# A change to a kernel

A Trainium2 kernel in raw Bass. Each change is traced through the code before it is run; then its result is given, and at the end why.

## The inputs

From the reference program:

~~~python
D_MODEL = 1024
BATCH = 1
SEQ = 1024
DEPTH = 1
D_MIX = D_MODEL
D_RWKV = D_MIX // 2
D_CONV = D_MIX - D_RWKV
HEAD_DIM = 64
N_RWKV_HEADS = D_RWKV // HEAD_DIM
N_CONV_GROUPS = D_CONV // HEAD_DIM
W_LORA = 32
A_LORA = 32
V_LORA = 32
G_LORA = 96
CONV_WIDTH = 31
FFN_CONV_WIDTH = 3
D_FF = 2816
GLU_COLS = 2 * D_CONV
RWKV_COLS = 3 * D_RWKV + W_LORA + A_LORA + G_LORA
COLS_FIRST = GLU_COLS + RWKV_COLS
COLS_REST = COLS_FIRST + V_LORA
RMS_EPS = 1e-6
LN_EPS = 1e-5
GN_EPS = 64e-5
CHUNK = 64
N_META = 16
PAD = CHUNK - N_META
A_KDIM = 128
A_HEADS = D_MODEL // A_KDIM
A_FDIM = A_HEADS * A_KDIM
A_WIDTH = D_MODEL // 2
A_VDIM = A_WIDTH // A_HEADS
POOL_WINDOWS = (2, 4, 8, 16)
B_GROUPS = 4
B_WIDTH = D_MODEL // 2
B_GDIM = B_WIDTH // B_GROUPS
N_BRANCH = 2
SPLITS = (A_FDIM, 2 * A_FDIM, 2 * A_FDIM + A_WIDTH, 2 * A_FDIM + 2 * A_WIDTH,
          2 * A_FDIM + 2 * A_WIDTH + B_WIDTH, 2 * A_FDIM + 2 * A_WIDTH + B_WIDTH + D_MODEL)
CONV_W = 3
EPS = 1e-6
def setup_inputs(seed=0):
    out = dict(first_inputs(seed))
    for name, value in second_inputs(seed + 1).items():
        if name != "x":
            out[name + "_2"] = value
    return out
def setup_inputs(seed=0):
    import zlib
    import numpy as np
    out = dict(_drawn_inputs(seed))
    spreads = {}
    factors = {'decay_up': 3.453,
     'lnx_b': 8.0,
     'cconv_b': 4.359,
     'cln_b': 8.0,
     'ffn_conv_b': 6.46,
     'meta_tokens_2': 4.113,
     'lb_logits_2': 3.359,
     'norm1_g_2': 2.817,
     'b_f_2': 8.0,
     'head_norm_g_2': 5.998,
     'conv_b_2': 64.0,
     'pool_scale_2': 2.812,
     'norm2_g_2': 8.0}
    for name, (base, spread) in spreads.items():
        noise = np.random.default_rng([zlib.crc32(name.encode()), seed]).standard_normal(out[name].shape)
        drawn = base * np.exp(spread * noise) if base else spread * noise
        out[name] = __import__('jax').numpy.asarray(drawn.astype(out[name].dtype))
    for name, factor in factors.items():
        out[name] = (out[name] * factor).astype(out[name].dtype)
    return out
~~~

## The kernel

This version passes the check below. Parts that the changes do not touch are left out, as marked.

~~~python
import itertools
from collections import namedtuple
from contextlib import ExitStack
import concourse.bass as bass
from concourse import mybir
import numpy as np
ALU = mybir.AluOpType
ACT = mybir.ActivationFunctionType
AX = mybir.AxisListType
F32 = mybir.dt.float32
F32R = mybir.dt.float32r
P = 128
T = 1024
D = 1024
KD = D // P
NT = T // P
META = 16
T2 = T + META
# ... lines 19 to 21 left out
THIRD = -(-T2 // 6) * 2
THIRDS = [(0, THIRD), (THIRD, THIRD), (2 * THIRD, T2 - 2 * THIRD)]
BY_TILES = [(0, META + 3 * P), (META + 3 * P, 3 * P), (META + 6 * P, 2 * P)]
H = 8
# ... lines 26 to 28 left out
PAIRS = H // 2
# ... lines 30 to 39 left out
def param_rows():
    pieces, first, row = [], {}, 0
    for name, rows in PARAMS:
        first[name] = row
# ... lines 44 to 50 left out
PIECES, FIRST, ROWS = param_rows()
# ... lines 52 to 71 left out
    at, first = 0, {}
    for name, a in out.items():
        first[name] = (at, a.shape[1])
        at += a.shape[1]
    return np.ascontiguousarray(np.concatenate(list(out.values()), axis=1).astype(np.float32)), first
CONSTS, CONST_AT = shape_constants()
class Made:
    def __init__(self, sem, names):
        self.sem, self.names, self.before, self.turn, self.next = sem, list(names), list(names), len(names), 0
    def order(self, names):
        self.before, self.names = self.names, list(names)
# ... lines 83 to 110 left out
LOW = 3584
WOUT_SMALL = 17920
class Scope:
# ... lines 114 to 123 left out
        first = -(-self.at // 128) * 128 if dt == F32R else -(-self.at // 32) * 32
        self.at = first + 4 * int(np.prod(shape[1:]))
        return self.nc.alloc_sbuf_tensor_at(f"{self.tag}_{name}", shape, dt, offset=first)
    def ps(self, name, shape, dt=F32):
        return self.ctx.enter_context(self.nc.psum_tensor(f"{self.tag}_{name}", shape, dt))
    def sem(self, name):
        handle = self.nc.alloc_semaphore(f"{self.tag}_{name}")
        self.used.append(handle)
        return handle
    def block(self):
        return self.ctx.enter_context(self.nc.Block())
def clear_semaphores(nc):
    nc.clear_and_free_semaphores(Scope.used)
    Scope.used = []
# ... lines 138 to 144 stand in the diff
Branch = namedtuple("Branch", "raw w_hi w_lo gates oa ob")
Mixed = namedtuple("Mixed", "o_lo_ready w_lo_ready product_ready gated mix_lo_ready")
EarlyWout = namedtuple("EarlyWout", "w raw w_hi w_lo hi lo sources")
FirstWout = namedtuple("FirstWout", "first_hi")
FirstUp = namedtuple("FirstUp", "first_load second_load first_hi first_lo first_dense second_dense early_hi early_lo "
# ... lines 150 to 176 left out
def first_norm(nc, ins, consts, table, ident, turned, x_src, gain, hi, lo, col_mu, col_landed, following):
    with Scope(nc, "norm1", at=TOKENS1) as s:
# ... lines 179 to 195 left out
        def sync(sp):
            def load_x(i):
                sp.dma_start(x[:, i, :], x_src[:, i, :]).then_inc(x_landed[i], 16)
            load_x(0)
            sp.dma_start(ident[:], const_of(consts, "ident")).then_inc(ident_landed, 16)
# ... lines 201 to 243 left out
        def vector(dve):
# ... lines 245 to 250 left out
            def split(i):
                dve.wait_ge(hi_ready, i + 1)
                nc.vector.tensor_tensor(lo[:, :, columns(i)], turned[i % 2][:], hi[:, :, columns(i)].bitcast(F32),
                                        ALU.subtract).then_inc(lo_ready, 1)
# ... lines 255 to 268 left out
            nc.vector.tensor_copy(table[:, 0:ROWS], row_bank.rearrange("p a b -> p (a b)")[:, 0:ROWS]).then_inc(
# ... lines 270 to 296 left out
class Stream:
    def __init__(self, s, projected, spare):
        self.raw = s.sb("w_raw", [P, KD, P])
        self.spare = spare.sb("w_raw_spare", [P, KD, P])
        self.hi = s.sb("w_hi", [P, 2, KD, P], F32R)
        self.lo = s.sb("w_lo", [P, 2, KD, P], F32R)
# ... lines 303 to 310 left out
    def load(self, sp, n, slot, src, first=False):
# ... lines 312 to 322 left out
    def split_lo(self, eng, tensor_tensor, n, slot, m=P):
        eng.wait_ge(self.hi_ready, n + 1)
        tensor_tensor(self.lo[:, slot, :, 0:m], self.raw_of(n, m),
                                self.hi[:, slot, :, 0:m], ALU.subtract).then_inc(self.lo_ready, 1)
# ... lines 327 to 334 left out
def first_projections(nc, ins, table, col_mu, col_landed, hi, lo, c, rkv, low, conv, projected, quarter0):
# ... lines 336 to 338 left out
    order = [("low", 0, 64), ("low", 1, 96)] + [("rkv", n, P) for n in (4, 5, 6, 7, 0, 1, 2, 3, 8, 9, 10, 11)]
    steps = GLU + len(order)
    between = [15, 14, 14, 6] + [6, 6, 7, 6, 6, 5, 6, 7, 6, 0, 6, 6, 5, 0]
    with Scope(nc, "proj1", at=WEIGHTS1) as s:
# ... lines 343 to 360 left out
        def first_load(sp, n):
            st.load(sp, n, n, source(n), first=True)
        def first_hi(act, n):
# ... lines 364 to 392 left out
        def scalar(act):
# ... lines 394 to 406 left out
            def seed(f):
                act.wait_ge(st.psum_free, 2 * f + 2)
                column, bias = FIRST["cconv_w"] + f, FIRST["cconv_b"] + f
                nc.scalar.activation(conv[:, f, :], c[:, f, 0:T], ACT.Identity, scale=table[:, column:column + 1],
                                     bias=table[:, bias:bias + 1]).then_inc(projected.seeded, 1)
# ... lines 412 to 467 left out
def first_taps(nc, dve, table, c, conv, projected):
    todo = iter([(f, t) for f in range(4) for t in range(min(f, 1), CONVW)])
    def taps(n):
        for f, t in itertools.islice(todo, n):
            column = FIRST["cconv_w"] + 4 * t + f
            if t == 0:
                bias = FIRST["cconv_b"] + f
                nc.vector.tensor_scalar(conv[:, f, :], c[:, f, 0:T], table[:, column:column + 1],
                                        table[:, bias:bias + 1], ALU.mult, ALU.add).then_inc(projected.tapped, 1)
# ... lines 477 to 483 left out
RAWS = 3
EARLY = 4
# ... lines 486 to 506 left out
    order = [(n, 0) for n in ADMIT] + [("lba0", 0), ("lba1", 0)]
# ... lines 508 to 523 left out
def early_wout_buffers(nc, w, hi, lo, rkv, conv):
    def at(offset, name, dt=F32R):
        return Scope(nc, "wout1", at=offset).sb(name, [P, D], dt)
    raw = [at(offset, f"raw{e}", F32) for e, offset in enumerate(WOUT1_SLOTS[2 * EARLY:])]
    places = [(WOUT1_SLOTS[2 * n], WOUT1_SLOTS[2 * n + 1]) for n in range(EARLY)]
    places += [(WOUT1_LATE[2 * n], WOUT1_LATE[2 * n + 1]) for n in range(KD - EARLY)]
    w_hi, w_lo = ([at(place[part], f"{name}{k}") for k, place in zip(WOUT1_ORDER, places)]
                  for part, name in enumerate(("w_hi", "w_lo")))
    return EarlyWout(w, raw, w_hi, w_lo, hi, lo, [t[:, f, :] for t in (rkv, conv) for f in range(4)])
def recurrence1(nc, ins, consts, table, ident, rkv, low, c, conv, projected, wout):
    place = quarter_pieces()
    CONSTS_LANDED = 16 * 8
    with Scope(nc, "rec1") as s:
# ... lines 537 to 555 left out
        slots = [WEIGHTS1 + n * KD * P * 4 for n in range(7)]
        lba, xt, lm1, xx, lm0, kk, tt = (at(slots[n]).sb(name, shape) for n, (name, shape) in enumerate((
# ... lines 558 to 608 left out
        def eight(name, q, b):
            tile, row = walked[name]
# ... lines 611 to 639 left out
        def bank(name, q):
# ... lines 641 to 649 left out
        def load(sp):
# ... lines 651 to 654 left out
            for name, tile in masks.items():
                sp.dma_start(tile[:], const_of(consts, name)).then_inc(consts_landed, 16)
            for n, name in enumerate(("before", "upto")):
                sp.dma_start(both[:, n, :], const_of(consts, name)).then_inc(consts_landed, 16)
            for name, tile in (("chunk_run", run_mask0), ("expand", expand0)):
                sp.dma_start(tile[:], const_of(consts, name)).then_inc(consts_landed, 16)
# ... lines 661 to 1240 left out
        def tensor_pieces(pe):
# ... lines 1242 to 1266 left out
            def spread(h, q):
# ... lines 1268 to 1396 left out
            def key_spread(q):
# ... lines 1398 to 1400 left out
                outs = [start_piece(f"kkx{h}", q) for h in range(2)]
# ... lines 1402 to 1586 left out
def project_and_norm(nc, tag, w, hi, lo, x, ident, gain, x_src, following, post_gain=None, x_dst=None,
# ... lines 1588 to 1591 left out
    order = WOUT1_ORDER if early else list(range(KD))
    done = EARLY if early else 0
    with Scope(nc, tag, at=WOUT1_REST if early else STAGE) as s:
        if mixed:
            w_hi, w_lo = ([Scope(nc, tag, at=at).sb(f"{n}{k}", [P, D], F32R)[:] for k, at in enumerate(places)]
                          for n, places in (("w_hi", WOUT2_HI), ("w_lo", WOUT2_LO)))
            raws = Scope(nc, tag, at=WOUT2_RAW)
            raw = [raws.sb(f"raw{e}", [P, D]) for e in range(RAWS)]
            normed = Scope(nc, tag, at=WOUT2_NORMED).sb("normed", [P, 2, D])
            s.at = WOUT2_REST
        else:
            w_hi, w_lo = ([t[order.index(k)][:] for k in range(KD)] for t in (early.w_hi, early.w_lo))
            raw = early.raw
# ... lines 1605 to 1641 left out
        def bank(n):
# ... lines 1643 to 1651 left out
        def first_hi(act):
# ... lines 1653 to 1727 left out
                    pe.wait_ge(following.summed_sem, following.summed(tile_at[summed_tile], "T2"))
# ... lines 1729 to 1864 left out
            following.token_sums(dve, 6, turned_of(tiles - 2), ("T2",))
# ... lines 1866 to 1869 left out
def feed_forward(nc, tag, ins, table, ident, hi, lo, f, second, post_gain, out_dst, x_src=None, gain=None, meta_src=None,
# ... lines 1871 to 1900 left out
    with Scope(nc, tag, at=STAGE if second else STAGE1) as s:
# ... lines 1902 to 1921 left out
        slots = [(w03[0][:, 0], w03[1][:, 0]), (w12[0][:, 0], w12[1][:, 0]), (w12[0][:, 1], w12[1][:, 1]),
# ... lines 1923 to 1929 left out
        row = T2P if second else T
# ... lines 1931 to 1964 left out
        tail = Scope(nc, tag, at=t_at + 4 * D)
# ... lines 1966 to 1970 left out
        tail = Scope(nc, tag, at=LOW)
# ... lines 1972 to 2031 left out
        def first_load(sp):
# ... lines 2033 to 2102 left out
        def plain_split_lo(pool, n):
# ... lines 2104 to 2107 left out
            w, raw = plain_operands(n)
# ... lines 2109 to 2166 left out
        def gpsimd(pool):
            tt = nc.gpsimd.tensor_tensor
# ... lines 2169 to 2256 left out
        def dense(pe, n):
            if second:
                o, first, columns = plain_pieces(0)[min(n, 2)]
                late = columns - P
                piece = (o, first, columns) if n < 2 else (o[:, 0:late], first, late) if n == 2 else (
                    o[:, late:columns], first + late, P)
            else:
                at, columns = ((0, 512), (512, 256), (768, 128), (896, 128))[n]
                piece = (out[0][:, at // 512, at % 512:at % 512 + columns], c0 + at, columns)
            return plain_product(0, [piece])
        def first_dense(pe):
# ... lines 2268 to 2270 left out
        def second_dense(pe):
# ... lines 2272 to 2274 left out
        def tensor(pe):
# ... lines 2276 to 2379 left out
            dense(pe, 3).then_inc(plain_up, 1)
# ... lines 2381 to 2419 left out
        def plain_split_hi(act, n):
# ... lines 2421 to 2424 left out
            w, raw = plain_operands(n)
            nc.scalar.activation(w[0][:], raw[:], ACT.Copy).then_inc(plain_hi, 1)
        def first_hi(act):
            plain_split_hi(act, 0)
        def scalar(act):
# ... lines 2430 to 2432 left out
            def statistics(n, src, scratch, col, sums_sem, std_sem):
                m = src.shape[0]
                activation(scratch, src, ACT.Square, accum_out=sums[0:m, col:col + 1]).then_inc(sums_sem, 1)
# ... lines 2436 to 2627 left out
        def vector(dve):
# ... lines 2629 to 2655 left out
            def split_tile(n):
                dve.wait_ge(hi_ready, n + 1)
                cols = new_columns(n)
                vec.tensor_tensor(new_lo[:, :, cols], turned[(n + 1) % 2][:, :, 0:new_rows(n)], new_hi[:, :, cols].bitcast(F32),
                                  ALU.subtract).then_inc(lo_ready, 1)
# ... lines 2661 to 2692 left out
            def plain_hidden_lo(g):
                dve.wait_ge(plain_hid_hi, g + 1)
                vec.tensor_tensor(hid_lo[:, g % 2, :], staged, hid_hi[:, g % 2, :].bitcast(F32), ALU.subtract).then_inc(
# ... lines 2696 to 2805 left out
            vec.tensor_tensor(hid20[1][:, 1, :], staged, hid20[1][:, 0, :].bitcast(F32), ALU.subtract).then_inc(
# ... lines 2807 to 2839 left out
FULL2 = T2 // P
TAIL2 = T2 - FULL2 * P
LEVELS2 = 7
UNITS = 4
# ... lines 2844 to 2860 left out
    first = 3 * len(FIRST_BLOCKS) + 3 * u + sum(s < u for s in LONGER)
    return list(range(first, first + 3 + (u in LONGER)))
def columns_of_piece(p):
    return BY_TILES[p] if p < 3 else THIRDS[p % 3]
def mixer_pieces():
    order = []
    for n in range(len(FIRST_BLOCKS)):
        order += [("dense", 3 * n + b) for b in range(3)]
        if 2 <= n < 6:
            order += [(f"mapped{b}", n - 2) for b in range(3)]
    for u in range(H * UNITS):
        dense = pieces_of_slot(u)
        spreads = [(f"spread{b}", u // 8 - 1) for b in range(3)] if u % 8 == 1 and u > 8 else []
        order += [("dense", dense[0])] + spreads[0:1]
        if u % 8 == 0:
            order += [(f"vt{b}", u // 8) for b in range(3)]
        order += [("kt", u), ("dense", dense[1])] + spreads[1:2]
        if u and u % 8 == 0:
# ... lines 2879 to 2886 stand in the diff
    w = ins["w_in_2"][0]
    place = mixer_pieces()
    slots = H * UNITS
    tail_pieces = range(pieces_of_slot(slots)[0], 3 * CHUNKS2)
    def piece(block, b):
        return 3 * BLOCKS2.index(block) + b
    with Scope(nc, "mix2", at=STAGE) as s:
        slot = Scope(nc, "mix2", at=SLOT)
        raw = slot.sb("raw", [P, KD, P])
# ... lines 2896 to 2901 left out
        w_hi = [h.sb(f"w_hi{e}", [P, KD, P], F32R) for e, h in enumerate((slot, s))]
        w_lo = [h.sb(f"w_lo{e}", [P, KD, P], F32R) for e, h in enumerate((slot, s))]
# ... lines 2904 to 2926 left out
        sums, part = (carve(1, T2)[:, 0, :] for _ in range(2))
        assert s.at <= SLOT
        sc = s.ps("sc", [P, 2, 512])
        out = s.ps("out", [P, 2, 512])
        e = s.ps("e", [P, BANKS, 512])
        upd = s.ps("upd", [P, 512])
# ... lines 2933 to 2938 left out
        pool_step, diff_ready = s.sem("pool_step"), s.sem("diff_ready")
        f_ready, total_ready, tree_ready, qa_ready, kl_ready = (
            s.sem(n) for n in ("f_ready", "total_ready", "tree_ready", "qa_ready", "kl_ready"))
        sc_ready, masked, paired, added, out_ready, upd_ready, state_ready, o_ready = (
# ... lines 2943 to 2948 stand in the diff
            return P if i < FULL2 else TAIL2
        def tiles_of(u):
            g = u % UNITS
            return [2 * g, 2 * g + 1] + ([FULL2] if g == UNITS - 1 else [])
# ... lines 2953 to 2957 left out
        def number(u, i):
            return (u // UNITS) * TILES2 + i
# ... lines 2960 to 2979 left out
        def bank(name, n):
# ... lines 2981 to 2989 left out
        def await_block_taken(eng, blk):
            for b in (1, 2):
                await_taken(eng, "dense", piece(blk, b))
        def load_raw(sp, n):
            blk = BLOCKS2[n]
            sp.dma_start(raw[:], w[:, blk * P:(blk + 1) * P].rearrange("(k p) m -> p k m", p=P)).then_inc(raw_landed, 16)
        def first_load(sp):
            load_raw(sp, 0)
        def sync(sp):
            for n in range(1, CHUNKS2):
                sp.wait_ge(lo_ready, n)
                load_raw(sp, n)
                if n == 1:
                    sp.wait_ge(join.x_ready, NT)
                    sp.dma_start(rate[:], const_of(consts, "pool_rate")).then_inc(consts_landed, 16)
                    sp.dma_start(w_pool[:], ins["w_pool_2"][0].rearrange("g c d -> c g d")).then_inc(consts_landed, 16)
                    sp.dma_start(masks[:, 1, :], const_of(consts, "eye")).then_inc(consts_landed, 16)
                    sp.dma_start(masks[:, 2:8, :].rearrange("p a b -> p (a b)"), const_of(consts, "levels")).then_inc(
                        consts_landed, 16)
                    sp.dma_start(window[:], const_of(consts, "head_window")).then_inc(consts_landed, 16)
                    sp.dma_start(expand[:], const_of(consts, "expand")).then_inc(consts_landed, 16)
# ... lines 3011 to 3014 left out
        def gpsimd(pool):
            tt = nc.gpsimd.tensor_tensor
            def weight_lo(n):
                pool.wait_ge(hi_ready, n + 1)
                tt(w_lo[n % 2][:], raw[:], w_hi[n % 2][:], ALU.subtract).then_inc(lo_ready, 1)
            def decay_totals(u):
                for l in range(TOTALS):
# ... lines 3022 to 3026 left out
                    tt(total(u, l + 1), whole[:, :, 0], whole[:, :, 1], ALU.mult).then_inc(total_ready, 1)
# ... lines 3028 to 3035 left out
            for u in range(slots):
                if u + 1 < slots:
                    decay_totals(u + 1)
                for p in pieces_of_slot(u):
                    weight_lo_by(p)
# ... lines 3041 to 3047 stand in the diff
                await_piece(act, "dense", 3 * (n - 2) + 2)
                await_piece(act, "dense", 3 * (n - 2) + 1)
            nc.scalar.activation(w_hi[n % 2][:], raw[:], ACT.Copy).then_inc(hi_ready, 1)
        def first_hi(act):
            weight_hi(act, 0)
        def scalar(act):
            activation = nc.scalar.activation
            def evacuate(p):
                blk, (c, m) = BLOCKS2[p // 3], columns_of_piece(p)
                await_piece(act, "dense", p)
                src = bank("dense", p)[:, 0:m]
                if blk >= GS:
# ... lines 3060 to 3062 left out
                    activation(ev[:, store % 2, 0:m], src, ACT.Copy).then_inc(taken("dense", p), 1)
                    await_taken(act, "dense", p)
                    act.dma_start(proj[:, blk - GS, c:c + m], ev[:, store % 2, 0:m]).then_inc(stored[store % 2], 16)
                else:
# ... lines 3067 to 3077 left out
                    elif blk >= FS:
# ... lines 3079 to 3082 left out
                        if h >= 3 and h % 2:
                            await_piece(act, "sum", h // 2 - 1)
# ... lines 3085 to 3091 left out
                    activation(dst[:, c:c + m], src, ACT.Copy).then_inc(taken("dense", p), 1)
# ... lines 3093 to 3100 left out
            def activate_gate(j):
                await_block_taken(act, OS + j)
                activation(oa[:, j, :], oa[:, j, :], ACT.Silu).then_inc(og_active, 1)
# ... lines 3104 to 3114 left out
            def keys_turned(u):
# ... lines 3116 to 3118 left out
                activation(kt[:, u % 2], bank("kt", u)[:, 0:2 * P].rearrange("p (i b) -> p i b", b=P), ACT.Copy).then_inc(
# ... lines 3120 to 3127 left out
            def result(u):
# ... lines 3129 to 3132 left out
                act.wait_ge(out_ready, number(u, tiles_of(u)[-1]) + 1)
                activation(o[hp, (u // 8) % 2, cols_of(u)], out[hp, u % 2, 0:width(u)], ACT.Copy).then_inc(o_ready, 1)
            def squares(j):
                act.wait_ge(o_ready, 8 * (j + 1))
# ... lines 3137 to 3139 left out
            def deviation(j):
                await_piece(act, "sum", j)
# ... lines 3142 to 3146 left out
                last.then_inc(taken("sum", j), 1)
            def branch_weight():
                act.wait_ge(branch_landed, 32)
                activation(branch.w_hi[0][:], branch.raw[0][:], ACT.Copy).then_inc(branch_w_ready, 1)
            def split_ob(k):
                activation(branch.ob[0][:, k, :], ob[:, k, :], ACT.Copy).then_inc(ob_hi_ready, 1)
# ... lines 3153 to 3163 left out
            for u in range(slots):
                dense = pieces_of_slot(u)
# ... lines 3166 to 3173 left out
                evacuate(dense[1])
# ... lines 3175 to 3179 left out
                for p in dense[2:]:
                    evacuate(p)
            evacuate(tail_pieces[0])
            evacuate(tail_pieces[1])
            result(slots - 1)
            squares(PAIRS - 1)
            evacuate(tail_pieces[2])
# ... lines 3187 to 3195 stand in the diff
            for b in range(2):
                act.wait_ge(stored[b], 16 * 24)
        def vector(dve):
            vec = nc.vector
# ... lines 3200 to 3204 left out
            def windows(g):
# ... lines 3206 to 3209 left out
                src, dst, other = p, sums, part
# ... lines 3211 to 3219 left out
                vec.scalar_tensor_tensor(diff[:, g % 2, :], src, 1.0 / 2 ** (g + 1), p, ALU.mult,
                                         ALU.subtract).then_inc(diff_ready, 1)
# ... lines 3222 to 3252 left out
            def whole_tiles(u):
# ... lines 3254 to 3264 left out
                if u >= 3:
                    dve.wait_ge(out_ready, number(u - 3, tiles_of(u - 3)[-1]) + 1)
# ... lines 3267 to 3272 left out
            def mask(u, i):
# ... lines 3274 to 3280 left out
                vec.tensor_tensor(mk[g % 2][0:n, 1 + at.start:1 + at.stop, 0:m], src[:, at, 0:m], masks[0:n, at, 0:m],
                                  ALU.mult).then_inc(masked, 1)
                dve.wait_ge(masked, g + 1)
# ... lines 3284 to 3308 left out
            def inverse(j):
                await_taken(dve, "sum", j)
                if j:
                    for b in (1, 2):
                        await_piece(dve, f"spread{b}", j - 1)
                vec.reciprocal(inv[:], std[:]).then_inc(inv_ready, 1)
            def finish(j, b):
                hg = table[:, FIRST["head_norm_g_2"] + j:FIRST["head_norm_g_2"] + j + 1]
                dve.wait_ge(og_active, j + 1)
                cs = slice(3 * b * GROUP, min(3 * (b + 1) * GROUP, T2))
                await_piece(dve, f"spread{b}", j)
                vec.scalar_tensor_tensor(o[:, j % 2, cs], bank(f"spread{b}", j)[:, 0:cs.stop - cs.start], hg, o[:, j % 2, cs],
                                         ALU.mult, ALU.mult).then_inc(taken(f"spread{b}", j), 1)
                await_taken(dve, f"spread{b}", j)
                last = vec.tensor_tensor(oa[:, j, cs], o[:, j % 2, cs], oa[:, j, cs], ALU.mult)
                if b == 2:
# ... lines 3325 to 3331 stand in the diff
            vec.memset(std[:], 1.0)
            vec.memset(masks[0:C1, 0, :], 1.0)
            vec.memset(masks[C1:P, 0, :], 0.0)
            dve.wait_ge(prepared, 2)
            for i in range(2):
                vec.tensor_tensor(lower[:, 1 + i, :], logits[:, i, :], lower[:, 0, :], ALU.subtract).then_inc(prepared, 1)
# ... lines 3338 to 3389 left out
                    whole_tiles(u + 1)
                if u and u % 8 == 0:
                    inverse(u // 8 - 1)
            mask(slots - 1, FULL2)
            state(slots - 1, FULL2 - 1)
# ... lines 3395 to 3404 stand in the diff
                pe.wait_ge(e_free[b], c - 1)
            return e[:, b, :]
        def end_piece(last, name, n):
            last.then_inc(e_ready[place[name, n][0]], 1)
        def dense_piece(pe, p, ks=range(KD)):
            n, (c, m) = p // 3, columns_of_piece(p)
            if ks[0] == 0:
                pe.wait_ge(lo_ready, n + 1)
                start_piece(pe, "dense", p)
            dst = e[:, place["dense", p][0], :]
            for kd in ks:
                for part_, (a, b) in enumerate(((w_hi, hi), (w_hi, lo), (w_lo, hi))):
                    last = nc.tensor.matmul(dst[:, 0:m], a[n % 2][:, kd, :], b[:, kd, c:c + m],
                                            start=kd == 0 and part_ == 0, stop=kd == KD - 1 and part_ == 2)
            if ks[-1] == KD - 1:
                end_piece(last, "dense", p)
        def first_dense(pe):
            dense_piece(pe, 0)
        def second_dense(pe):
            dense_piece(pe, 1, range(KD // 2))
        def rest_of_second(pe):
            dense_piece(pe, 1, range(KD // 2, KD))
        def tensor(pe):
            mm = nc.tensor.matmul
            def dense(p):
                dense_piece(pe, p)
# ... lines 3431 to 3452 left out
            def scores(u, i):
                g, n = number(u, i), size(i)
                pe.wait_ge(tree_ready, tree(u, TREE - 1))
                if g >= 2:
                    pe.wait_ge(masked, g - 1)
# ... lines 3458 to 3473 left out
            def outputs(u, i):
# ... lines 3475 to 3478 left out
                if first:
                    if u >= 2:
                        pe.wait_ge(o_ready, u - 1)
# ... lines 3482 to 3488 left out
                if i == FULL2:
                    pe.wait_ge(state_ready, h * FULL2 + i)
# ... lines 3491 to 3521 left out
            def spread(j, b):
# ... lines 3523 to 3539 left out
            for u in range(slots):
                pieces, tiles, earlier = pieces_of_slot(u), tiles_of(u), before(u)
# ... lines 3542 to 3561 left out
                if u == slots - 1:
                    outputs(u, tiles[0])
                if spreading:
                    spread(u // 8 - 1, 2)
                dense(pieces[2])
                for i in tiles[2:]:
                    scores(u, i)
                for p in pieces[3:]:
                    dense(p)
            dense(tail_pieces[0])
            outputs(slots - 1, FULL2 - 1)
            dense(tail_pieces[1])
            outputs(slots - 1, FULL2)
# ... lines 3575 to 3585 stand in the diff
    raw = [at(a, f"raw{e}", [P, KD, P]) for e, a in enumerate((108544, 182528))]
    w_hi = [at(a, f"w_hi{e}", [P, KD, P], F32R) for e, a in enumerate((112640, 186624))]
    w_lo = [at(a, f"w_lo{e}", [P, KD, P], F32R) for e, a in enumerate((178432, 190720))]
    gates = at(MIXED, "gates", [P, 2, 2, T2])
# ... lines 3590 to 3596 stand in the diff
    gates_landed = [s.sem(f"gates_landed{e}") for e in range(2)]
    gates_active = s.sem("gates_active")
    o_hi_ready, o_lo_ready, w_hi_ready, w_lo_ready = (
        s.sem(n) for n in ("o_hi_ready", "o_lo_ready", "w_hi_ready", "w_lo_ready"))
# ... lines 3601 to 3609 stand in the diff
                sp.wait_ge(w_lo_ready, n - 2)
            for b in range(2):
                sp.dma_start(raw[n % 2][:, 4 * b:4 * b + 4, :], w[b][:, n * P:(n + 1) * P].rearrange(
                    "(k p) m -> p k m", p=P)).then_inc(w_landed[n % 2], 16)
        for n in range(KD):
# ... lines 3615 to 3619 left out
            for b in range(2):
                sp.dma_start(gates[:, e, b, :], proj[:, n + 8 * b, :]).then_inc(gates_landed[e], 16)
    def gpsimd(pool):
        for n in range(1, KD):
            e = n % 2
            pool.wait_ge(w_hi_ready, n)
            nc.gpsimd.tensor_tensor(w_lo[e][:], raw[e][:], w_hi[e][:], ALU.subtract).then_inc(w_lo_ready, 1)
    def tensor(pe):
        for n in range(KD):
# ... lines 3629 to 3644 stand in the diff
            act.wait_ge(w_landed[n % 2], 32 * ((n + 1) // 2))
            if n >= 2:
                act.wait_ge(product_ready, 2 * (n - 1))
            nc.scalar.activation(w_hi[n % 2][:], raw[n % 2][:], ACT.Copy).then_inc(w_hi_ready, 1)
        def gate(n):
            act.wait_ge(gates_landed[n % 2], 32 * (n // 2 + 1))
            nc.scalar.activation(gates[:, n % 2], gates[:, n % 2], ACT.Sigmoid).then_inc(gates_active, 1)
        for hi, _, full in split:
# ... lines 3653 to 3655 left out
        for n in range(KD):
# ... lines 3657 to 3660 left out
            else:
                following.first_hi(act)
            act.wait_ge(mixed, n + 1)
            nc.scalar.activation(mix_hi[:, n, :], gates[:, n % 2, 0, :], ACT.Copy).then_inc(mix_hi_ready, 1)
    def vector(dve):
        vec = nc.vector
        for n, (hi, lo, full) in enumerate(split):
            dve.wait_ge(o_hi_ready, n + 1)
            vec.tensor_tensor(lo, full, hi.bitcast(F32), ALU.subtract).then_inc(o_lo_ready, 1)
        for n in range(KD):
            e = n % 2
            dve.wait_ge(gates_active, n + 1)
            for i, b in enumerate((1, 0)):
# ... lines 3674 to 3681 stand in the diff
            dve.wait_ge(mix_hi_ready, n + 1)
            vec.tensor_tensor(mix_lo[:, n, :], gates[:, e, 0, :], mix_hi[:, n, :].bitcast(F32),
                              ALU.subtract).then_inc(mix_lo_ready, 1)
    def stage(following):
        return Stage(sync, gpsimd, tensor, lambda act: scalar(act, following), vector)
    return stage, Mixed(o_lo_ready, w_lo_ready, product_ready, gated, mix_lo_ready)
SCRATCH = [("proj2", (P, CHUNKS2 - GS, T2)), ("x_mid", (P, NT, D)), ("x3", (P, NT, D)), ]
def program(nc, ins, consts, out, scratch):
    x_src = ins["x"].rearrange("b (i p) d -> p (b i) d", p=P)
    Scope.used = []
    with Scope(nc, "top") as s:
        ident = s.sb("ident", [P, P])
        table = s.sb("table", [P, ROWS])
        x = Scope(nc, "tokens", at=TOKENS).sb("x", [P, NT, D])
        blk1, blk2 = Scope(nc, "blk1", at=FEATURES), Scope(nc, "blk2", at=FEATURES)
        first = [blk1.sb(n, [P, KD, T], F32R) for n in ("hi", "lo")]
        second = [blk2.sb(n, [P, KD, T2P], F32R)[:, :, 0:T2] for n in ("hi", "lo")]
        with Scope(nc, "mixed1", side="right") as r:
# ... lines 3700 to 3708 stand in the diff
        col_mu = m.sb("col_mu", [P, 2])
        low = m.sb("low", [P, 2, T])
        col_landed = m.sem("col_landed")
        projected = Projected(*(m.sem(n) for n in Projected._fields))
        with Scope(nc, "in1", at=CONV_IN) as g:
            c = g.sb("c", [P, 4, CONVW - 1 + T])
            hi = g.sb("hi", [P, KD, T], F32R)
            lo = g.sb("lo", [P, KD, T], F32R)
            conv = r.sb("conv", [P, 4, T])
            wout = early_wout_buffers(nc, ins["w_out"][0], first[0], first[1], rkv, conv)
            recurrence, quarter0, first_sum = recurrence1(nc, ins, consts, table, ident, rkv, low, c, conv, projected, wout)
            turned = [g.ps(f"turned{e}", [P, KD, P]) for e in range(2)]
            projections, beginning = first_projections(nc, ins, table, col_mu, col_landed, hi, lo, c, rkv, low, conv,
                                                       projected, quarter0)
            norm = first_norm(nc, ins, consts, table, ident, turned, x_src, ins["norm_pre_mix"], hi, lo, col_mu, col_landed,
                              beginning)
            run(nc, "first", norm, projections, recurrence)
    return wout, first_sum
def middle(nc, ins, consts, table, ident, x, x_src, wout, first_sum, first, second, branch, scratch):
    hi1, lo1 = first
    hi, lo = second
    proj, x_mid = scratch["proj2"], scratch["x_mid"]
    kept = Scope(nc, "mixed2", at=MIXED)
    ob = kept.sb("ob", [P, 4, T2])
    oa = kept.sb("oa", [P, 4, T2])
    with Scope(nc, "join") as j:
        join = Join(*(j.sem(n) for n in Join._fields))
        mixer, first_block = mixer2(nc, ins, consts, table, ident, hi, lo, proj, oa, ob, join, branch)
        ffn, first_up = feed_forward(nc, "ffn1", ins, table, ident, hi1, lo1, x, False, ins["norm_post_ffn"], scratch["x3"],
                                     x_src=x_mid, gain=ins["norm1_g_2"], meta_src=ins["meta_tokens_2"], new_hi=hi,
                                     new_lo=lo, join=join, following=first_block)
# ... lines 3740 to 3750 stand in the diff
                                            scratch["x3"], first_up, meta_src=ins["meta_tokens_2"], mixed=mixed)
        run(nc, "ending", branch(first_wout), wout, ffn)
def kernel(**inputs):
    import concourse.bacc as bacc
    from concourse.bass_utils import run_bass_kernel_spmd
    nc = bacc.Bacc("TRN2", target_bir_lowering=False, num_devices=1, dynamic_dma_scratch_size=1024)
    arrays, ins = {}, {}
    for name, a in inputs.items():
# ... lines 3759 to 3761 left out
        ins[name] = nc.dram_tensor(name, a.shape, F32, kind="ExternalInput").ap()
    arrays["shape_constants"] = CONSTS
    consts = nc.dram_tensor("shape_constants", CONSTS.shape, F32, kind="ExternalInput").ap()
    out_t = nc.dram_tensor("out", (1, T, D), F32, kind="ExternalOutput").ap()
    out = out_t.rearrange("b (i p) d -> p (b i) d", p=P)
    scratch = {n: nc.dram_tensor(n, sh, F32).ap() for n, sh in SCRATCH}
# ... lines 3768 to 3770 left out
~~~

## The check

Each version is built for the chip and then run in the instruction-level simulator with its race detector on. The run must end, and the outputs must be finite and agree with the reference within bounds. A version can fail by a data race, a semaphore race, a deadlock, NaN or inf, wrong values, a read of memory that it has not written, or a refusal by the build. The simulator fills memory that was never written with NaN and refuses most reads of bytes that still belong to an earlier tile. The race detector takes semaphore waits and drains, with what follows from them, as order. Queue order serves between TensorE's matmuls and transposes, except in the row-tile case below; on another engine it does not order a compute instruction's write after an earlier compute instruction's read, whatever the distance. It also counts as data races, when nothing orders them, two engines on one PSUM bank and 32-partition quadrant, reads included; two matmuls from different row tiles of one tiling mode into one bank and quadrant; and two Pool instructions in which different Q7 cores both read or both write the same 16 partitions, the cores being counted from each operand's start partition. A wait on an engine's compute instruction covers its earlier compute instructions. Most reads of SBUF or PSUM bytes last written under another tensor's name are refused, padding included.

## Change 1, to the kernel above

~~~diff
--- before.py
+++ after.py
@@ -138,7 +138,7 @@
     nc.all_engine_barrier()
 Stage = namedtuple("Stage", "sync gpsimd tensor scalar vector")
 Join = namedtuple("Join", "drained x_ready lo_ready stored")
-First = namedtuple("First", "first_load first_hi first_dense second_dense rest_of_second")
+First = namedtuple("First", "first_load first_hi first_dense second_dense rest_of_second branch_banks")
 FirstProjection = namedtuple("FirstProjection", "first_load first_hi first_lo first_product")
 Projected = namedtuple("Projected", "product_ready lo_ready psum_free tapped seeded")
 Quarter0 = namedtuple("Quarter0", "load gpsimd tensor scalar vector")
@@ -2879,8 +2879,8 @@
             order.append(("sum", u // 8 - 1))
         order += spreads[2:3] + [("dense", p) for p in dense[2:]]
     tail = list(range(pieces_of_slot(H * UNITS)[0], 3 * CHUNKS2))
-    order += [("dense", p) for p in tail[:4]] + [("sum", PAIRS - 1)] + [("dense", p) for p in tail[4:]]
-    order += [(f"spread{b}", PAIRS - 1) for b in range(3)]
+    order += [("dense", p) for p in tail[:4]] + [("sum", PAIRS - 1)] + [("dense", p) for p in tail[4:-1]]
+    order += [(f"spread{b}", PAIRS - 1) for b in range(3)] + [("dense", tail[-1])]
     assert sum(name == "dense" for name, _ in order) == 3 * CHUNKS2 and sorted(BLOCKS2) == list(range(CHUNKS2))
     return {key: (n % BANKS, n // BANKS + 1) for n, key in enumerate(order)}
 def mixer2(nc, ins, consts, table, ident, hi, lo, proj, oa, ob, join, branch):
@@ -2943,6 +2943,7 @@
             s.sem(n) for n in ("sc_ready", "masked", "paired", "added", "out_ready", "upd_ready", "state_ready", "o_ready"))
         squared, inv_ready, scaled, finished = (s.sem(n) for n in ("squared", "inv_ready", "scaled", "finished"))
         branch_landed, branch_w_ready, ob_hi_ready = (s.sem(n) for n in ("branch_landed", "branch_w_ready", "ob_hi_ready"))
+        branch_lo_ready, ob_lo_ready = s.sem("branch_lo_ready"), s.sem("ob_lo_ready")
         def summed_at(m):
             return (row_set(1), m - 3) if 3 <= m < 6 else (row_set(0), m if m < 3 else m - 3)
         def size(i):
@@ -3041,7 +3042,7 @@
             for p in tail_pieces:
                 weight_lo_by(p)
             pool.wait_ge(branch_w_ready, 1)
-            tt(branch.w_lo[0][:], branch.raw[0][:], branch.w_hi[0][:], ALU.subtract)
+            tt(branch.w_lo[0][:], branch.raw[0][:], branch.w_hi[0][:], ALU.subtract).then_inc(branch_lo_ready, 1)
         def weight_hi(act, n):
             act.wait_ge(raw_landed, 16 * (n + 1))
             if n >= 2:
@@ -3187,9 +3188,9 @@
             split_ob(0)
             split_ob(1)
             evacuate(tail_pieces[3])
+            split_ob(2)
             deviation(PAIRS - 1)
             branch_weight()
-            split_ob(2)
             split_ob(3)
             for p in tail_pieces[4:]:
                 evacuate(p)
@@ -3325,7 +3326,8 @@
                     last.then_inc(finished, 1)
             def split_ob(k):
                 dve.wait_ge(ob_hi_ready, k + 1)
-                vec.tensor_tensor(branch.ob[1][:, k, :], ob[:, k, :], branch.ob[0][:, k, :].bitcast(F32), ALU.subtract)
+                vec.tensor_tensor(branch.ob[1][:, k, :], ob[:, k, :], branch.ob[0][:, k, :].bitcast(F32),
+                                  ALU.subtract).then_inc(ob_lo_ready, 1)
             logits = table[:, FIRST["lb_logits_2"]:FIRST["lb_logits_2"] + 16].rearrange("p (r c) -> p r c", r=2)
             vec.tensor_tensor(lower[:, 0, :], logits[:, 0, :], logits[:, 1, :], ALU.max).then_inc(prepared, 1)
             vec.memset(eps[:], RMS_EPS).then_inc(prepared, 1)
@@ -3395,10 +3397,10 @@
             for row in range(2):
                 split_ob(row)
             inverse(PAIRS - 1)
-            for row in range(2, 4):
-                split_ob(row)
+            split_ob(2)
             for b in range(3):
                 finish(PAIRS - 1, b)
+            split_ob(3)
         def start_piece(pe, name, n):
             b, c = place[name, n]
             if c > 1:
@@ -3575,11 +3577,30 @@
             dense(tail_pieces[2])
             dense(tail_pieces[3])
             sums_of(PAIRS - 1)
-            for p in tail_pieces[4:]:
+            for p in tail_pieces[4:-1]:
                 dense(p)
             for b in range(3):
                 spread(PAIRS - 1, b)
-    return Stage(sync, gpsimd, tensor, scalar, vector), First(first_load, first_hi, first_dense, second_dense, rest_of_second)
+            dense(tail_pieces[-1])
+            pe.wait_ge(masked, number(slots - 1, FULL2) + 1)
+            pe.wait_ge(o_ready, slots)
+            pe.wait_ge(branch_lo_ready, 1)
+            for kd in range(EARLY_ROWS):
+                pe.wait_ge(ob_lo_ready, kd + 1)
+                branch_rows(pe, branch, banks_of(branch_banks), 0, 1, kd)
+    branch_banks = (sc[:], out[:, 0, :])
+    return Stage(sync, gpsimd, tensor, scalar, vector), First(first_load, first_hi, first_dense, second_dense, rest_of_second,
+                                                              branch_banks)
+EARLY_ROWS = 2
+def banks_of(banks):
+    return (banks[0][:, 0, :], banks[0][:, 1, :], banks[1])
+def branch_rows(pe, branch, outs, e, b, k):
+    x_hi, x_lo = branch.ob if b else branch.oa
+    for part, (w, x) in enumerate(((branch.w_hi, x_hi), (branch.w_hi, x_lo), (branch.w_lo, x_hi))):
+        for o, (c, m) in zip(outs, THIRDS):
+            mm = pe.matmul(o[:, 0:m], w[e][:, 4 * b + k, :], x[:, k, c:c + m], start=k == 0 and part == 0,
+                           stop=k == 3 and part == 2)
+    return mm
 def branch_buffers(nc):
     def at(offset, name, shape, dt=F32):
         return Scope(nc, "branch", at=offset).sb(name, shape, dt)
@@ -3590,7 +3611,7 @@
     oa = [at(86528, "oahi", [P, 4, T2], F32R), at(116736, "oalo", [P, 4, T2], F32R)]
     ob = [at(145152, "obhi", [P, 4, T2], F32R), at(161792, "oblo", [P, 4, T2], F32R)]
     return Branch(raw, w_hi, w_lo, gates, oa, ob)
-def branches(nc, ins, buffers, proj, oa_full, mix_hi, mix_lo, s):
+def branches(nc, ins, buffers, proj, oa_full, mix_hi, mix_lo, first_banks, s):
     w = [ins["w_branch_a_2"][0], ins["w_branch_b_2"][0]]
     raw, w_hi, w_lo, gates, oa, ob = buffers
     w_landed = [s.sem(f"w_landed{e}") for e in range(2)]
@@ -3601,9 +3622,10 @@
     product_ready, gated, mixed, mix_hi_ready, mix_lo_ready = (
         s.sem(n) for n in ("product_ready", "gated", "mixed", "mix_hi_ready", "mix_lo_ready"))
     split = [(oa[0][:, k, :], oa[1][:, k, :], oa_full[:, k, :]) for k in range(4)]
-    pieces = [(c, m, bank) for bank, (c, m) in enumerate(THIRDS)]
     with Scope(nc, "branch") as banks:
-        out = [banks.ps(f"out{e}", [P, 3, 512]) for e in range(2)]
+        banks.ps("first_banks", [P, 3, 512])
+        own = banks.ps("out", [P, 3, 512])
+    out = [first_banks, (own[:, 0:2, :], own[:, 2, :])]
     def sync(sp):
         def weight(n):
             if n >= 3:
@@ -3629,16 +3651,13 @@
             e = n % 2
             if n:
                 pe.wait_ge(w_lo_ready, n)
-            for i, (b, hi, lo) in enumerate(((1, *ob), (0, *oa))):
+            for i, b in enumerate((1, 0)):
                 if n:
                     pe.wait_ge(gated, 2 * (n - 1) + i + 1)
-                for k in range(4):
+                for k in range(0 if n or i else EARLY_ROWS, 4):
                     if n == 0 and i:
                         pe.wait_ge(o_lo_ready, k + 1)
-                    for part, (x, y) in enumerate(((w_hi, hi), (w_hi, lo), (w_lo, hi))):
-                        for c, m, bank in pieces:
-                            mm = nc.tensor.matmul(out[i][:, bank, 0:m], x[e][:, 4 * b + k, :], y[:, k, c:c + m],
-                                                  start=k == 0 and part == 0, stop=k == 3 and part == 2)
+                    mm = branch_rows(pe, buffers, banks_of(out[i]), e, b, k)
                 mm.then_inc(product_ready, 1)
     def scalar(act, following):
         def weight_hi(n):
@@ -3674,8 +3693,8 @@
                 g = gates[:, e, b, :]
                 dve.wait_ge(product_ready, 2 * n + i + 1)
                 g2 = g[:, 0:2 * THIRD].rearrange("p (a b) -> p a b", a=2)
-                vec.tensor_tensor(g2, out[i][:, 0:2, 0:THIRD], g2, ALU.mult)
-                vec.tensor_tensor(g[:, 2 * THIRD:], out[i][:, 2, 0:T2 - 2 * THIRD], g[:, 2 * THIRD:],
+                vec.tensor_tensor(g2, out[i][0][:, :, 0:THIRD], g2, ALU.mult)
+                vec.tensor_tensor(g[:, 2 * THIRD:], out[i][1][:, 0:T2 - 2 * THIRD], g[:, 2 * THIRD:],
                                   ALU.mult).then_inc(gated, 1)
             dve.wait_ge(gated, 2 * n + 2)
             vec.tensor_tensor(gates[:, e, 0, :], gates[:, e, 0, :], gates[:, e, 1, :], ALU.add).then_inc(mixed, 1)
@@ -3700,9 +3719,9 @@
             wout, first_sum = first_mixer(nc, ins, consts, table, ident, x_src, r, first)
             clear_semaphores(nc)
             branch = branch_buffers(nc)
-            oa = middle(nc, ins, consts, table, ident, x, x_src, wout, first_sum, first, second, branch, scratch)
+            oa, first_banks = middle(nc, ins, consts, table, ident, x, x_src, wout, first_sum, first, second, branch, scratch)
         clear_semaphores(nc)
-        ending(nc, ins, table, ident, x, branch, oa, second, scratch, out)
+        ending(nc, ins, table, ident, x, branch, oa, first_banks, second, scratch, out)
 def first_mixer(nc, ins, consts, table, ident, x_src, r, first):
     rkv = r.sb("rkv", [P, 12, T])
     with Scope(nc, "mix1", at=FEATURES) as m:
@@ -3740,11 +3759,11 @@
         project, _ = project_and_norm(nc, "wout1", ins["w_out"][0], hi1, lo1, x, ident, ins["norm_pre_ffn"], x_src, first_up,
                                       post_gain=ins["norm_post_mix"], x_dst=x_mid, early=wout, first_sum=first_sum)
         run(nc, "middle", project, ffn, mixer)
-    return oa
-def ending(nc, ins, table, ident, x, buffers, oa, second, scratch, out):
+    return oa, first_block.branch_banks
+def ending(nc, ins, table, ident, x, buffers, oa, first_banks, second, scratch, out):
     hi, lo = second
     with Scope(nc, "branch") as b:
-        branch, mixed = branches(nc, ins, buffers, scratch["proj2"], oa, hi, lo, b)
+        branch, mixed = branches(nc, ins, buffers, scratch["proj2"], oa, hi, lo, first_banks, b)
         ffn, first_up = feed_forward(nc, "ffn2", ins, table, ident, hi, lo, x, True,
                                      ins["final_norm_g_2"].rearrange("(a d) -> a d", a=1), out)
         wout, first_wout = project_and_norm(nc, "wout2", ins["w_out_2"][0], hi, lo, x, ident, ins["norm2_g_2"],
~~~

### Trace

1. The diff, hunk by hunk.
 - `First` gains `branch_banks`.
 - `mixer_pieces`: the last tail dense piece moves behind the three `spread` pieces of pair 3.
 - Two semaphores, `branch_lo_ready` and `ob_lo_ready`. Pool's last subtraction and the Vector `split_ob` now increment them.
 - Scalar: `split_ob(2)` moves ahead of `deviation(PAIRS - 1)` and `branch_weight()`.
 - Vector: `split_ob(3)` moves behind the three `finish` calls.
 - TensorE: the last tail piece follows the spreads. Then three waits and two `branch_rows` calls, each behind a further `ob_lo_ready` wait, write `sc` (two banks) and `out[:, 0, :]`.
 - `branch_rows` and `banks_of` are new.
 - `branches` takes the old handles as its first output, reserves three banks as `first_banks`, allocates `own`, and skips k = 0, 1 of the first product. The Vector reads are re-indexed.
 - `middle` and `ending` pass the banks on.

2. Piece order. The map is now t0..t3, sum3, t4..t[-2], spread0, spread1, spread2, t[-1]. TensorE issues t0..t3, `sums_of(PAIRS - 1)`, `for p in tail_pieces[4:-1]`, three spreads, `dense(tail_pieces[-1])`. The two sequences match, and the number of keys is unchanged, so the assertion on dense pieces still counts 3 * CHUNKS2.

3. Can the new order deadlock? `start_piece` waits on `e_free[b]` for the previous holder of the bank. If BANKS is 3 (sc 2, out 2, upd 1 leave three of eight), t[-1] follows spread0 in its bank. Spread0 is released by `finish(PAIRS - 1, 0)` on Vector.
 - Vector's tail is split 0, split 1, inverse, split 2, finish 0..2, split 3.
 - Split 2 needs `ob_hi_ready` 3, given by Scalar's third split, which now precedes `deviation`.
 - `inverse` needs the sum piece taken, which is the work of `deviation`. That needs TensorE's sum, issued before any spread.
 - The spreads may need the banks of t3, sum3 and t4..t[-2]. Scalar evacuates all of these without waiting for a spread, and its fourth split has no printed wait.
 - Only then does Scalar block on t[-1], while Vector's finishes do not depend on that evacuation.
 The chain has no cycle.

4. Do the `e_free` counts stay unambiguous with spread0 (Vector) and t[-1] (Scalar) in one bank? Each piece starts only after the preceding `taken` increment of its bank, so the increments remain sequential across the two engines. Their sequence numbers come from the same `place` dictionary.

5. New writes into `sc`. Its readers are the masks on Vector. The last tile is number(31, 8) = 7 * 9 + 8 = 71, with TILES2 = 9 from FULL2 = 8 plus the 16-row tail. The wait is `masked` >= 72. The `then_inc(masked, 1)` sits on the instruction that reads `src`, and the earlier mask reads are on the same engine. The existing reuse guard, `pe.wait_ge(masked, g - 1)` for g >= 2, uses the same release two tiles back. Both `sc` banks are free after 72.

6. New writes into `out[:, 0, :]`. Slots with even u use it, the last being u = 30. `result(u)` reads `out[hp, u % 2, ...]` and increments `o_ready` once per slot. `squares(j)` waits for 8 * (j + 1), confirming one increment per slot. The wait for 32 covers u = 30 and u = 31. Scalar issues `result(slots - 1)` before t2, so the increment is not behind anything TensorE still owes. Earlier matmuls into these banks have completed before these readers could finish.

7. Operands of the early rows.
 - Weights: Pool waits `branch_w_ready` 1 and subtracts into `w_lo[0]`, then increments `branch_lo_ready`. One TensorE wait therefore covers `w_hi[0]` through Scalar and `w_lo[0]` through Pool.
 - Data: for kd = 0 the wait is `ob_lo_ready` 1; for kd = 1 it is 2. Vector raises these in row order 0, 1, 2, 3, each after `ob_hi_ready` k + 1, so high and low rows are both in place.
 - Weight columns are 4 * 1 + kd, namely 4 and 5: the second half of raw, loaded from `w_branch_b_2`. That is the factor of `ob`, as in the removed loop's pair `(1, *ob)`.

8. Accumulation. THIRD = 348, so the pieces are 348, 348 and 344 columns, one bank each; each output is at most 512 fp32 columns. For k = 0, part = 0 each bank gets one `start`. k = 1 adds. After the boundary, k = 2, 3 add with no start, and `stop` falls at k = 3, part 2. Does the boundary lose the partial sum? The Trainium skill's PSUM page states that the written bits and data persist across executes and that the bits change only by TensorE instructions, so a semaphore clear and barrier leave them intact. No other TensorE write to these banks is printed in between.

9. The range in the ending: `range(0 if n or i else EARLY_ROWS, 4)` gives k = 2, 3 for n = 0, i = 0. For n = 0, i = 1 it gives 0..3 with `o_lo_ready` waits 1..4. For n = 1 and n = 7, i = 0 it gives 0..3 after `gated` 1 and 13. Thus the skip occurs only where the early work was done, and later starts wait for Vector's read.

10. Names and bank addresses. `sc` is the first PSUM allocation of mixer2, `out` the second: banks 0, 1 and 2, provided nothing else is live. `first_banks` reserves the first three in the ending and is never written or read; `own` takes the next three. All writes and reads of the first product use the names `sc` and `out`, so the last writer's name agrees with the reader's. The Trainium skill does not say how a builder treats a handle whose allocation has ended; the addresses in that handle remain fixed.

11. Vector's reads: `out[i][0][:, :, 0:THIRD]` is [P, 2, 348], matching `g2`. `out[i][1][:, 0:T2 - 2 * THIRD]` is [P, 344]. Each instruction still has one PSUM input and one SBUF input, within the skill's limit of one PSUM tensor input.

12. Scalar's earlier `split_ob(2)`. It writes 145152 + 2 * 4160 = 153472 to 157632, now before `deviation`, which used to await the sum matmuls. Does anything read by those matmuls lie there? The carved buffers and SLOT are in left-out lines, so the overlap cannot be formed. By then Scalar has awaited t3, so TensorE's preceding slot work is done; only sum and spread operands would matter. No printed line puts them there. The source row `ob[:, 2, :]` comes from the `mapped` pieces placed among the first blocks; its producing wait is left out.

13. Vector's later `split_ob(3)` only delays a write, to 174272 to 178432. Its consumer is the ending, behind the block end and barrier. The ending's gates overlay `ob` at MIXED, but only after that same boundary. The early rows read the split copies in any case.

14. The later t[-1] reads the last weight slot. No further block's weight load follows, since the `load_raw` calls in `sync` go only up to CHUNKS2 - 1, so delaying its read exposes it to no overwrite by a later block's weights. Its store is still counted by `stored[b]` at 16 * 24.

15. Weighing. No certain fault appears. The riskiest access is the early product in `sc` and `out`, closed by `pe.wait_ge(masked, number(slots - 1, FULL2) + 1)` and `pe.wait_ge(o_ready, slots)`. What remains is a possible race from the moved row 2 write over unseen storage, then a builder objection to the old handles. The forecast is a pass.

Verdict before the run: it passes the check (chance of passing: 75 in 100).

### Result

The version passed the check. It also gave the right result on a Trainium2 chip.

## Why change 1 passed

A near version read memory that it had not written, or went out of bounds:

~~~text
RuntimeError: Attempt to read data for psum tensor branch_out0 (id: 21) accessed memory that's potentially conflicting with
  - mix2_sc (line 128, 
~~~

From that version to this one (the hunks that bear on the fault; one other is left out):

~~~diff
--- before.py
+++ after.py
@@ -3588,7 +3588,11 @@
             for kd in range(EARLY_ROWS):
                 pe.wait_ge(ob_lo_ready, kd + 1)
-                branch_rows(pe, branch, (sc[:, 0, :], sc[:, 1, :], out[:, 0, :]), 0, 1, kd)
-    return Stage(sync, gpsimd, tensor, scalar, vector), First(first_load, first_hi, first_dense, second_dense, rest_of_second)
+                branch_rows(pe, branch, banks_of(branch_banks), 0, 1, kd)
+    branch_banks = (sc[:], out[:, 0, :])
+    return Stage(sync, gpsimd, tensor, scalar, vector), First(first_load, first_hi, first_dense, second_dense, rest_of_second,
+                                                              branch_banks)
 EARLY_ROWS = 2
+def banks_of(banks):
+    return (banks[0][:, 0, :], banks[0][:, 1, :], banks[1])
 def branch_rows(pe, branch, outs, e, b, k):
     x_hi, x_lo = branch.ob if b else branch.oa
@@ -3608,5 +3612,5 @@
     ob = [at(145152, "obhi", [P, 4, T2], F32R), at(161792, "oblo", [P, 4, T2], F32R)]
     return Branch(raw, w_hi, w_lo, gates, oa, ob)
-def branches(nc, ins, buffers, proj, oa_full, mix_hi, mix_lo, s):
+def branches(nc, ins, buffers, proj, oa_full, mix_hi, mix_lo, first_banks, s):
     w = [ins["w_branch_a_2"][0], ins["w_branch_b_2"][0]]
     raw, w_hi, w_lo, gates, oa, ob = buffers
@@ -3620,5 +3624,7 @@
     split = [(oa[0][:, k, :], oa[1][:, k, :], oa_full[:, k, :]) for k in range(4)]
     with Scope(nc, "branch") as banks:
-        out = [banks.ps(f"out{e}", [P, 3, 512]) for e in range(2)]
+        banks.ps("first_banks", [P, 3, 512])
+        own = banks.ps("out", [P, 3, 512])
+    out = [first_banks, (own[:, 0:2, :], own[:, 2, :])]
     def sync(sp):
         def weight(n):
@@ -3652,5 +3658,5 @@
                     if n == 0 and i:
                         pe.wait_ge(o_lo_ready, k + 1)
-                    mm = branch_rows(pe, buffers, [out[i][:, bank, :] for bank in range(3)], e, b, k)
+                    mm = branch_rows(pe, buffers, banks_of(out[i]), e, b, k)
                 mm.then_inc(product_ready, 1)
     def scalar(act, following):
@@ -3688,6 +3694,6 @@
                 dve.wait_ge(product_ready, 2 * n + i + 1)
                 g2 = g[:, 0:2 * THIRD].rearrange("p (a b) -> p a b", a=2)
-                vec.tensor_tensor(g2, out[i][:, 0:2, 0:THIRD], g2, ALU.mult)
-                vec.tensor_tensor(g[:, 2 * THIRD:], out[i][:, 2, 0:T2 - 2 * THIRD], g[:, 2 * THIRD:],
+                vec.tensor_tensor(g2, out[i][0][:, :, 0:THIRD], g2, ALU.mult)
+                vec.tensor_tensor(g[:, 2 * THIRD:], out[i][1][:, 0:T2 - 2 * THIRD], g[:, 2 * THIRD:],
                                   ALU.mult).then_inc(gated, 1)
             dve.wait_ge(gated, 2 * n + 2)
@@ -3714,7 +3720,7 @@
             clear_semaphores(nc)
             branch = branch_buffers(nc)
-            oa = middle(nc, ins, consts, table, ident, x, x_src, wout, first_sum, first, second, branch, scratch)
+            oa, first_banks = middle(nc, ins, consts, table, ident, x, x_src, wout, first_sum, first, second, branch, scratch)
         clear_semaphores(nc)
-        ending(nc, ins, table, ident, x, branch, oa, second, scratch, out)
+        ending(nc, ins, table, ident, x, branch, oa, first_banks, second, scratch, out)
 def first_mixer(nc, ins, consts, table, ident, x_src, r, first):
     rkv = r.sb("rkv", [P, 12, T])
@@ -3754,9 +3760,9 @@
                                       post_gain=ins["norm_post_mix"], x_dst=x_mid, early=wout, first_sum=first_sum)
         run(nc, "middle", project, ffn, mixer)
-    return oa
-def ending(nc, ins, table, ident, x, buffers, oa, second, scratch, out):
+    return oa, first_block.branch_banks
+def ending(nc, ins, table, ident, x, buffers, oa, first_banks, second, scratch, out):
     hi, lo = second
     with Scope(nc, "branch") as b:
-        branch, mixed = branches(nc, ins, buffers, scratch["proj2"], oa, hi, lo, b)
+        branch, mixed = branches(nc, ins, buffers, scratch["proj2"], oa, hi, lo, first_banks, b)
         ffn, first_up = feed_forward(nc, "ffn2", ins, table, ident, hi, lo, x, True,
                                      ins["final_norm_g_2"].rearrange("(a d) -> a d", a=1), out)
~~~

The easiest place to break is the first branch product. Rows 0 and 1 are accumulated at the end of `mixer2`, and rows 2 and 3 are added in `branches`, after the mixer's PSUM scope has ended.

This version keeps one set of names. `branch_banks = (sc[:], out[:, 0, :])` goes through `middle` and `ending`, and `out = [first_banks, (own[:, 0:2, :], own[:, 2, :])]` makes later matmuls and Vector reads use the same handles. `banks.ps("first_banks", [P, 3, 512])` is an unused placeholder that likely moves `own` past those three banks.

The near version wrote the early rows to `sc` and `out`, then continued under `banks.ps(f"out{e}", [P, 3, 512])`. Its message refuses a read of `branch_out0` because of `mix2_sc`, which fits those lines. The reader was likely the first accumulating matmul; the message does not say. The rule comes from the check: most reads of bytes last written under another tensor's name are refused.

The sum itself survives because only `k == 0 and part == 0` starts a group, and the Trainium skill's PSUM page says only TensorE changes the written bits. The near version on a chip: not run.

The trace in hindsight. Step 10 decided it: the first product is written and read throughout as `sc` and `out`, with `own` elsewhere. Step 8 closed the accumulation, and steps 5 and 6 closed reuse of the banks.

The counts 348/348/344, 72, 32, 1 and 13 recount correctly.

Some closings rested on unprinted lines. Step 3 takes BANKS as 3 and says "Vector's finishes do not depend on that evacuation", though `finish` also waits on `og_active`, whose Scalar calls are not printed. Step 5 takes TILES2 as 9. Step 12 leaves the overlap of the moved row 2 write open. Step 10 leaves open how a handle past its scope is treated. The pass settles the deadlock, overlap and handle doubts for the check; the right chip result supports the banks.

To carry over. When a PSUM accumulation is carried from one scope into the next, check that every later matmul and read uses the handles of the first writes, that the new scope allocates its own banks elsewhere, and that no later matmul restarts the group.
